# A change to a kernel

A Trainium2 kernel in raw Bass. Each change is traced through the code before it is run; then its result is given, and at the end why.

## The inputs

From the reference program:

~~~python
D_MODEL = 1024
BATCH = 1
SEQ = 256
DEPTH = 1
HEAD_DIM = 64
N_HEADS_MIX = 8
BRANCH_WIDTH = N_HEADS_MIX * HEAD_DIM
N_BRANCHES = 3
IDX_HEADS = 16
IDX_DIM = 64
TOPK_MAX = 256
Q_BLOCK = 128
D_FF = 4 * D_MODEL
LN_EPS = 1e-5
DEEPNORM_ALPHA = (2.0 * DEPTH) ** 0.25
DEEPNORM_BETA = (8.0 * DEPTH) ** -0.25
FORGET_BIAS_MEAN = 3.0
IN_SIZES = (
    BRANCH_WIDTH, BRANCH_WIDTH, BRANCH_WIDTH,
    IDX_HEADS * IDX_DIM, IDX_DIM, IDX_HEADS,
    BRANCH_WIDTH, BRANCH_WIDTH, BRANCH_WIDTH,
    N_HEADS_MIX,
    BRANCH_WIDTH, BRANCH_WIDTH, BRANCH_WIDTH,
    N_BRANCHES * D_MODEL,
)
V_SECTIONS = (2, 8, 12)
IN_COLS = sum(IN_SIZES)
CHUNK = 64
EPS = 1e-6
HG_HEADS = 8
HG_DK = 128
HG_DV = D_MODEL // HG_HEADS
HG_WIDTH_K = HG_HEADS * HG_DK
HG_WIDTH_V = HG_HEADS * HG_DV
GDN_QK_HEADS = 8
GDN_V_HEADS = 16
GDN_DK = 128
GDN_DV = 128
GDN_WIDTH_K = GDN_QK_HEADS * GDN_DK
GDN_WIDTH_V = GDN_V_HEADS * GDN_DV
CONV_K = 4
D_FF_2 = 2816
IN_WIDTH = sum(IN_SIZES_2)
def setup_inputs(seed=0):
    out = dict(first_inputs(seed))
    for name, value in second_inputs(seed + 1).items():
        if name != "x":
            out[name + "_2"] = value
    return out
def setup_inputs(seed=0):
    import zlib
    import numpy as np
    out = dict(_drawn_inputs(seed))
    spreads = {}
    factors = {'b_forget': 59.528,
     'hgrn_lb_logits_2': 3.314,
     'hgrn_out_norm_2': 4.25,
     'gdn_out_norm_2': 3.673,
     'ffn2_norm_2': 3.152}
    for name, (base, spread) in spreads.items():
        noise = np.random.default_rng([zlib.crc32(name.encode()), seed]).standard_normal(out[name].shape)
        drawn = base * np.exp(spread * noise) if base else spread * noise
        out[name] = __import__('jax').numpy.asarray(drawn.astype(out[name].dtype))
    for name, factor in factors.items():
        out[name] = (out[name] * factor).astype(out[name].dtype)
    return out
~~~

## The kernel

This version passes the check below. Parts that the changes do not touch are left out, as marked.

~~~python
from contextlib import ExitStack
import concourse.bass as bass
from concourse import mybir
ALU = mybir.AluOpType
ACT = mybir.ActivationFunctionType
AX_X = mybir.AxisListType.X
F32 = mybir.dt.float32
F32R = mybir.dt.float32r
I32 = mybir.dt.int32
ds = bass.ds
P = 128
T = 256
TT = T // P
D = 1024
KT = D // P
HD = 64
NH = 8
# ... lines 18 to 25 left out
CHUNK = KT * CW
RING = 3
# ... lines 28 to 33 left out
SIZES = (BW, BW, BW, IDXH * HD, HD, IDXH, BW, BW, BW, NH, BW, BW, BW, 3 * D)
# ... lines 35 to 48 left out
FIRST = {name: sum(n for _, n in SECTIONS[:i]) for i, (name, _) in enumerate(SECTIONS)}
CHUNKS = sum(n for _, n in SECTIONS)
# ... lines 51 to 65 left out
def emit(nc, ctx, a, out):
    def sb(name, shape, dt=F32):
        return ctx.enter_context(nc.sbuf_tensor(name, shape, dt))
    def sem(name):
        return ctx.enter_context(nc.semaphore(name))
# ... lines 71 to 76 left out
    xb_hi, xb_lo = xb[:, 0, :, :], xb[:, 1, :, :]
    res = sb("res", [P, TT, D])
    ident = sb("ident", [P, P])
    ones = sb("ones", [P, P])
    tri = sb("tri", [P, P])
    below = sb("below", [P, P])
# ... lines 83 to 95 left out
    def grid(ap, **sizes):
        names = " ".join(sizes)
        return ap.rearrange(f"p ({names}) -> p {names}", **sizes)
    carve = Carver()
# ... lines 100 to 106 stand in the diff
    bfor = carve(NH)
    fgx = grid(carve(TT * NH), i=TT, h=NH)
    fgn = grid(carve(TT * NH), i=TT, h=NH)
    log_f = grid(carve(TT * NH), i=TT, h=NH)
    c_f = grid(carve(TT * NH), i=TT, h=NH)
    score = carve(3 * P)
    selb = carve(3 * P)
    top8 = grid(carve(16), i=2, n=8)
    qs_t, ks_t, qa_t, ka_t, qf_t, kf_t = (carve(T) for _ in range(6))
    wi_t = qs_t
    vfs = grid(carve(TT * T), i=TT, c=T)
    va = grid(carve(TT * BW), i=TT, c=BW)
    va_p = grid(carve(TT * P), i=TT, c=P)
    log_a = grid(carve(6 * P), e=2, k=3 * P)
# ... lines 121 to 129 stand in the diff
    rinv = [grid(carve(4), i=2, e=2) for _ in range(2)]
    spare = Carver()
    spare.at = ARENA - 2560
# ... lines 133 to 135 left out
    late.at = 24 * T + 64
# ... lines 137 to 145 left out
    keep.at = ARENA - 320
# ... lines 147 to 157 left out
    hq, hk, hf, hb = (mix(T) for _ in range(4))
# ... lines 159 to 186 left out
    vn0, vn1 = (grid(mix(2 * P), e=2, c=P) for _ in range(2))
# ... lines 188 to 190 left out
    zd = grid(mix(2 * P), i=TT, e=2, c=HD)
    yc = vn0
    ntc = grid(vn1.rearrange("p e c -> p (e c)"), i=TT, e=2, c=HD)
    xc, n21 = (grid(mix(2 * P), i=TT, e=2, c=HD) for _ in range(2))
# ... lines 195 to 198 left out
    M = ctx.enter_context(nc.psum_tensor("M", [P, 6, 512], F32))
# ... lines 200 to 203 left out
    def crossed(ap, apart, l):
        a = ap.ap
        return bass.AP(ap.tensor, ap.offset, [list(a[0]), [apart, TT], [2 << l, HD >> l], [1, 1 << l]])
# ... lines 207 to 210 left out
    def x_half(i, h):
        return M[:, 2 * i + h, :].rearrange("p (k t) -> p k t", t=P)
    def quad(ap, side):
# ... lines 214 to 219 stand in the diff
    par_loaded = sem("par_loaded")
    rows_loaded = sem("rows_loaded")
    gains_loaded = sem("gains_loaded")
# ... lines 223 to 232 left out
    lo_ready = sem("lo_ready")
    gemm_done = sem("gemm_done")
    evac = [sem(f"evac{b}") for b in range(2)]
# ... lines 236 to 248 stand in the diff
    prob_ready = [sem("proba_ready"), sem("probf_ready")]
    pt_done = [sem("pta_done"), sem("ptf_done")]
    pt_ready = [sem("pta_ready"), sem("ptf_ready")]
# ... lines 252 to 255 left out
        sem(n) for n in ("branch_used", "mrg_ready", "mh_ready", "ml_ready"))
    var_ready = sem("var_ready")
    ffr_ready, hh_ready, h_ready, ff_squared = (
        sem(n) for n in ("ffr_ready", "hh_ready", "h_ready", "ff_squared"))
# ... lines 260 to 263 left out
        sem(n) for n in ("ab_ready", "abln_ready", "g_ready", "gsum_done", "lb_exp"))
    hpv_done, hsq_ready, hss_done, hrs_ready, hfin, lt2_ready, qk_ready = (
        sem(n) for n in ("hpv_done", "hsq_ready", "hss_done", "hrs_ready", "hfin", "lt2_ready", "qk_ready"))
    eh_ready, lnf_ready, dd_ready, lev_exp, wl_ready, lev_done, sc_used, tok_done, tok_ready = (
        sem(n) for n in ("eh_ready", "lnf_ready", "dd_ready", "lev_exp", "wl_ready", "lev_done", "sc_used", "tok_done",
                         "tok_ready"))
    conv_ready, tap_ready, sq_ready, ss_done, rs_ready, vt_done, v_ready, gbc_ready, gam_done, lt_pre, lt_ready = (
        sem(n) for n in ("conv_ready", "tap_ready", "sq_ready", "ss_done", "rs_ready", "vt_done", "v_ready",
                         "gbc_ready", "gam_done", "lt_pre", "lt_ready"))
    qn_ready, kq_done, y0_ready, t_done, t_ready, ffn_step = (
        sem(n) for n in ("qn_ready", "kq_done", "y0_ready", "t_done", "t_ready", "ffn_step"))
    zz_done, zc_ready, ww_done, wt_done, xx_ready, yy_ready, yt_done, xc_ready, ntc_ready = (
        sem(n) for n in ("zz_done", "zc_ready", "ww_done", "wt_done", "xx_ready", "yy_ready", "yt_done", "xc_ready",
                         "ntc_ready"))
    vn0_done, vn0_ready, cross_done, r1_ready, vn1_done, vn1_ready, go_done = (
        sem(n) for n in ("vn0_done", "vn0_ready", "cross_done", "r1_ready", "vn1_done", "vn1_ready", "go_done"))
    gsq_ready, gss_done, grs_ready, ogh_ready, ogl_ready = (
        sem(n) for n in ("gsq_ready", "gss_done", "grs_ready", "ogh_ready", "ogl_ready"))
    gate_tanh, gate2_tanh = sem("gate_tanh"), sem("gate2_tanh")
    ohh_ready, ohl_ready, ym_ready, ymh_ready, yml_ready = (
        sem(n) for n in ("ohh_ready", "ohl_ready", "ym_ready", "ymh_ready", "yml_ready"))
# ... lines 285 to 307 left out
    def _(sp):
# ... lines 309 to 336 left out
        for lo_, col, n in ((0, O_KI, HD), (HD, O_KI, HD + IDXH), (P + IDXH, O_FG, NH)):
# ... lines 338 to 348 left out
        c0 = FIRST["pairs"]
# ... lines 350 to 354 left out
        c0 = FIRST["branch"]
# ... lines 356 to 379 left out
        c0 = FIRST["ff"]
        load_cols(c0, c0 % RING, w_f1, 0)
        sp.wait_ge(ml_ready, 2)
        for row, name in ((gain1, "ffn1_norm_2"), (gain_mix, "mix_norm_2")):
# ... lines 384 to 409 left out
        c0 = FIRST["heads"]
        with sp.Fori(0, GH) as h:
            for j, (left, right, step) in enumerate(((O_GQ, O_GK, P), (O_GV, O_GV + P, CW), (O_HQ, O_HF, P),
                                                     (O_GTH, O_GTG, P))):
                load_two(c0 + j + h * 6, (c0 + j) % RING, w_in2, left + h * step, right + h * step)
            for part in range(2):
                load_tok(c0 + 4 + part + h * 6, (c0 + 4 + part) % RING, part, h)
# ... lines 417 to 440 left out
    def _(pool):
        b = [0]
        def done(ins):
            b[0] += 1
            ins.then_inc(built, 1)
        def settle():
            pool.wait_ge(built, b[0])
        def blocks02(ap):
            return ap.rearrange("p (b c) -> p b c", b=3)[:, 0:3:2, :]
        done(nc.gpsimd.memset(ident[:], 0.0))
        done(nc.gpsimd.memset(ones[:], 1.0))
        settle()
        done(nc.gpsimd.affine_select(out=ident[:], in_=ident[:], pattern=[[-1, P]], compare_op=ALU.not_equal,
                                     fill=1.0, base=0, channel_multiplier=1))
        done(nc.gpsimd.memset(tri[:], 1.0))
        done(nc.gpsimd.memset(below[:], 1.0))
        done(nc.gpsimd.memset(caus, 0.0))
        done(nc.gpsimd.memset(strict, 1.0))
        done(nc.gpsimd.memset(eps[:, 0:1], LN_EPS))
        done(nc.gpsimd.memset(eps[:, 1:2], RMS_EPS))
        for h in range(NH):
            done(nc.gpsimd.memset(slopes[:, h:h + 1], -(2.0 ** (-8.0 * (h + 1) / NH))))
        done(nc.gpsimd.memset(lmask, 0.0))
        done(nc.gpsimd.memset(lmask_t, 0.0))
        settle()
        done(nc.gpsimd.affine_select(out=tri[:], in_=tri[:], pattern=[[1, P]], compare_op=ALU.is_ge,
                                     fill=0.0, base=0, channel_multiplier=-1))
        done(nc.gpsimd.affine_select(out=below[:], in_=below[:], pattern=[[-1, P]], compare_op=ALU.is_gt,
# ... lines 469 to 476 stand in the diff
                            allow_small_or_imprecise_dtypes=True))
        def level(l):
# ... lines 479 to 482 left out
            for view, base in ((right, 0), (left, -sz)):
                done(nc.gpsimd.memset(view, 1.0))
                settle()
                done(nc.gpsimd.affine_select(out=view, in_=view, pattern=[[-2 * sz, nb], [0, sz]],
                                             compare_op=ALU.is_ge, fill=0.0, base=base, channel_multiplier=1))
                settle()
                done(nc.gpsimd.affine_select(out=view, in_=view, pattern=[[2 * sz, nb], [0, sz]],
                                             compare_op=ALU.is_ge, fill=0.0, base=sz - 1 - base, channel_multiplier=-1))
        for l in range(LEVELS):
            level(l)
        for n in range(1, 3):
# ... lines 494 to 500 stand in the diff
        def settle():
            nc.scalar.drain()
        def split(base, i=0, step=0):
            slot, c = base % RING, base + i * step
            if isinstance(c, int) and c >= CHUNKS:
                return
            act.wait_ge(w_loaded[slot], loads(base) + i * (loads(base + step) - loads(base)))
            if base >= RING:
                act.wait_ge(gemm_done, c - RING + 1)
            if isinstance(c, int) and c == 0:
                nc.scalar.activation(small_cols(w_hi), small_cols(w_raw), ACT.Copy).then_inc(hi_ready, 1)
            else:
                nc.scalar.activation(w_hi[:, slot, :], w_raw[:, slot, :], ACT.Copy).then_inc(hi_ready, 1)
        def split_part(base, h, i, step):
            slot = base % RING
            act.wait_ge(w_loaded[slot], loads(base) + i * (loads(base + step) - loads(base)))
            act.wait_ge(gemm_done, base + i * step - RING + 1)
            part = slice(CHUNK // 2 * h, CHUNK // 2 * (h + 1))
            ins = nc.scalar.activation(w_hi[:, slot, part], w_raw[:, slot, part], ACT.Copy)
            if h == 1:
                ins.then_inc(hi_ready, 1)
        def split_half(c, h):
# ... lines 523 to 525 left out
            part = slice(CHUNK // 2 * h, CHUNK // 2 * (h + 1))
            ins = nc.scalar.activation(w_hi[:, slot, part], w_raw[:, slot, part], ACT.Copy)
            if h == 1:
                ins.then_inc(hi_ready, 1)
        def x_hi(n):
            for i in range(TT):
                for h in range(2):
                    act.wait_ge(xt_done, 4 * n + 2 * i + h + 1)
                    nc.scalar.activation(xa_hi[:, 4 * h:4 * h + 4, P * i:P * i + P], x_half(i, h), ACT.Copy).then_inc(xh_ready, 1)
        def log_exp_set():
            nc.scalar.add_instruction(mybir.InstLoadActFuncSet(
                name=nc.get_next_instruction_name(), engine=mybir.EngineType.Activation, act_func_set_id=LOG_EXP_SET))
        log_exp_set()
        x_hi(0)
# ... lines 540 to 546 stand in the diff
        settle()
        nc.scalar.activation(fgn, fgn, ACT.Ln, bias=1.0).then_inc(fln_ready, 1)
        def relu_dots(u):
# ... lines 550 to 553 left out
        def gate_copy(c, bank, tile):
            act.wait_ge(gemm_done, c + 1)
            nc.scalar.activation(gates[:, ds(tile, 2), :].rearrange("p n t -> p (n t)"), G[:, bank, :],
                                 ACT.Copy).then_inc(evac[bank], 1)
# ... lines 558 to 563 left out
        c0 = FIRST["pairs"]
        def softmax_exp(n, lg, p):
            act.wait_ge(max_ready[n], p + 1)
            for e in range(2):
                for i, (lo_, hi_) in enumerate(((0, P), (P, 3 * P))):
# ... lines 569 to 571 left out
        def pt_copy(n, bank, dst, p):
            act.wait_ge(pt_done[n], p + 1)
            nc.scalar.activation(dst, M[:, bank:bank + 2, 0:3 * P], ACT.Copy).then_inc(pt_ready[n], 1)
        def o_hi(n, bank, p):
            act.wait_ge(o_done[n], p + 1)
            nc.scalar.activation(xb_hi[:, ds(4 * n + p, 1), :].rearrange("p k t -> p (k t)"),
                                 M[:, bank, 0:T], ACT.Copy).then_inc(oh_ready[n], 1)
        with act.Fori(0, PAIRS) as p:
# ... lines 580 to 591 stand in the diff
            nc.scalar.activation(st2, st2, ACT.Exp).then_inc(ex_ready, 1)
            pt_copy(0, 0, pt_a, p)
            softmax_exp(1, log_fo, p)
# ... lines 595 to 602 left out
        c0 = FIRST["branch"]
        with act.Fori(0, 2) as half:
            for i in range(3):
                own = gates[:, ds(8 * i + half * 4, 4), :].rearrange("p n t -> p (n t)")
                nc.scalar.activation(own, own, ACT.Tanh, scale=0.5).then_inc(gate_tanh, 1)
                split(c0 + i + RING, half, 3)
            act.wait_ge(mrg_ready, half + 1)
            nc.scalar.activation(xa_hi[:, ds(half * 4, 4), :].rearrange("p k t -> p (k t)"), mrg,
                                 ACT.Copy, scale=0.5).then_inc(mh_ready, 1)
        log_exp_set()
        c0 = FIRST["wout"]
# ... lines 614 to 620 left out
        def ln_scale(n):
            act.wait_ge(ln_centred, n)
            settle()
            nc.scalar.activation(tmp[:, 0, :], tmp[:, 0, :], ACT.Copy, scale=stat[:, 34:35]).then_inc(ln_scaled, 1)
        act.wait_ge(built, BUILT_MASKS)
# ... lines 626 to 634 left out
        def ff_hi(g):
            r = g % 3
            act.wait_ge(ff_squared, g + 1)
            nc.scalar.activation(xb_hi[:, 2 * r:2 * r + 2, :].rearrange("p k t -> p (k t)"), ffs[:, r, :],
                                 ACT.Copy).then_inc(hh_ready, 1)
        c0 = FIRST["ff"]
# ... lines 641 to 673 left out
        def ffn(c0, h0):
            def hidden(c, i, step, n, k, tile, last=False):
# ... lines 676 to 682 left out
                nc.scalar.activation(xb_hi[:, tile, :], ffn_h[:, n, :], ACT.Copy).then_inc(hh_ready, 1)
# ... lines 684 to 708 left out
        c0 = FIRST["ffn1"]
# ... lines 710 to 728 left out
        c0 = FIRST["heads"]
        def head(i, gemm, main):
# ... lines 731 to 737 left out
            def raw_copy(j):
# ... lines 739 to 741 left out
                nc.scalar.activation(raw[:, 2 * j:2 * j + 2, 4:4 + T], G[:, 1 - j, :].rearrange("p (n t) -> p n t", n=2),
                                     ACT.Copy).then_inc(evac[1 - j], 1)
# ... lines 744 to 780 left out
            def o_hi(n, k0, k1):
# ... lines 782 to 784 left out
                nc.scalar.activation(xa_hi[:, k0:k1, :], o_h[:, k0:k1, :], ACT.Copy).then_inc(ohh_ready, 1)
            def y_copy(l):
# ... lines 787 to 789 left out
                if l == 0:
                    nc.scalar.activation(yc.rearrange("p i c -> p (i c)"), M[:, 5, 0:T], ACT.Copy).then_inc(yy_ready, 1)
                elif l < LEVELS - 2:
                    nc.scalar.activation(halved(yc.rearrange("p i c -> p (i c)"), l, 1), halved(M[:, 5, 0:T], l, 1),
                                         ACT.Copy).then_inc(yy_ready, 1)
                else:
                    nc.scalar.activation(yc[:, :, HD:P], M[:, 5, 0:T].rearrange("p (i c) -> p i c", i=TT)[:, :, HD:P],
                                         ACT.Copy).then_inc(yy_ready, 1)
# ... lines 798 to 819 left out
            if main:
                act.wait_ge(gemm_done, c0 + i * 6)
                nc.scalar.activation(tok[:, 1, :], M[:, 0, :], ACT.Copy).then_inc(tok_ready, 1)
# ... lines 823 to 867 left out
            if main:
                act.wait_ge(evac[1], EV_HEADS[1] + 3 + (i - 1) * 3)
                nc.scalar.activation(tok[:, :, P:512], tok[:, :, P:512], ACT.Silu)
                own = gates2[:, ds(i - 1, 1), :, :].rearrange("p n b t -> p (n b t)")
                nc.scalar.activation(own, own, ACT.Tanh, scale=0.5).then_inc(gate2_tanh, 1)
# ... lines 873 to 907 left out
            if gemm:
                act.wait_ge(vt_done, i + 1)
                nc.scalar.activation(vsd, M[:, 2, :].rearrange("p (i e c) -> p i e c", i=TT, e=2), ACT.Copy).then_inc(v_ready, 1)
# ... lines 911 to 930 left out
            if gemm:
# ... lines 932 to 937 left out
                nc.scalar.activation(xi, x0, ACT.Copy).then_inc(t_ready, 1)
# ... lines 939 to 943 left out
                nc.scalar.activation(n21, nt[:, :, :, HD:P], ACT.Copy)
# ... lines 945 to 950 left out
        for u in range(4):
            act.wait_ge(ym_ready, 2 * u + 2)
            nc.scalar.activation(xa_hi[:, 2 * u:2 * u + 2, :], o_h[:, 2 * u:2 * u + 2, :], ACT.Copy).then_inc(ymh_ready, 1)
            split(FIRST["wout2"] - 4 + u + RING)
        c0 = FIRST["wout2"]
# ... lines 956 to 968 left out
    def _(dve):
# ... lines 970 to 972 left out
        def low_of(dst, src, hi):
            return v.tensor_tensor(dst, src, hi.bitcast(F32), ALU.subtract)
        def w_low(base, i=0, step=0):
            slot, c = base % RING, base + i * step
            if isinstance(c, int) and c >= CHUNKS:
                return
            dve.wait_ge(hi_ready, c + 1)
            low_of(w_lo[:, slot, :], w_raw[:, slot, :], w_hi[:, slot, :]).then_inc(lo_ready, 1)
        def w_low_half(base, h, i=0, step=0):
            slot = base % RING
            dve.wait_ge(hi_ready, base + i * step + 1)
            part = slice(CHUNK // 2 * h, CHUNK // 2 * (h + 1))
            ins = low_of(w_lo[:, slot, part], w_raw[:, slot, part], w_hi[:, slot, part])
            if h == 1:
                ins.then_inc(lo_ready, 1)
        def x_low_half(n, h):
            for i in range(TT):
                dve.wait_ge(xh_ready, 4 * n + 2 * i + h + 1)
                low_of(xa_lo[:, 4 * h:4 * h + 4, P * i:P * i + P], x_half(i, h),
# ... lines 992 to 997 left out
        low_of(small_cols(w_lo), small_cols(w_raw), small_cols(w_hi)).then_inc(lo_ready, 1)
# ... lines 999 to 1004 left out
        w_low(1)
        w_low(2)
# ... lines 1007 to 1009 left out
        w_low(3)
        qi_copy(0)
        dve.wait_ge(wi_done, 1)
        v.tensor_copy(wi, M[:, 4, 0:TT * SMALL].rearrange("p (i h) -> p i h", i=TT))
        settle()
# ... lines 1015 to 1021 stand in the diff
                h = 4 * u + e
                for i, (lo_, hi_) in enumerate(((0, P), (P, 3 * P))):
                    if h == 0:
                        ins = v.tensor_scalar(score[:, lo_:hi_], relu_d[:, e, lo_:hi_], wi[:, i, h:h + 1], None, ALU.mult)
                    else:
                        ins = v.scalar_tensor_tensor(out=score[:, lo_:hi_], in0=relu_d[:, e, lo_:hi_],
                                                     scalar=wi[:, i, h:h + 1], in1=score[:, lo_:hi_],
                                                     op0=ALU.mult, op1=ALU.add)
# ... lines 1030 to 1032 left out
        def va_copy(u):
            c = FIRST["va"] + u
            dve.wait_ge(gemm_done, c + 1)
# ... lines 1036 to 1048 stand in the diff
        qi_copy(3)
        w_low(7)
        add_scores(2)
        va_copy(0)
        w_low(8)
        add_scores(3)
        va_copy(1)
        w_low(9)
        dve.wait_ge(built, BUILT_MASKS)
        v.tensor_tensor(score, score, caus, ALU.add)
        settle()
        tiles = ((0, P), (P, 3 * P))
        for r in range(TOPK // 8):
            if r in (1, 4, 7):
                w_low(10 + (r - 1) // 3)
            for i, (lo_, hi_) in enumerate(tiles):
                v.max(out=top8[:, i, :], in_=score[:, lo_:hi_])
            settle()
            for i, (lo_, hi_) in enumerate(tiles):
# ... lines 1068 to 1070 left out
        v.tensor_scalar(selb, score, TAKEN / 2, NEG, ALU.is_gt, ALU.mult)
        settle()
        v.tensor_tensor(selb, selb, caus, ALU.add)
        settle()
        c0 = FIRST["pairs"]
        w_low(13)
        def pair_copy(j, p, q_t, k_t):
            dve.wait_ge(gemm_done, c0 + j + 1 + p * 6)
            bank = (c0 + j) % 2
            v.tensor_scalar(q_t, G[:, bank, 0:T], HD ** -0.5, None, ALU.mult)
# ... lines 1081 to 1085 left out
        def normalise(n, lg, p):
# ... lines 1087 to 1089 left out
            for e in range(2):
                for i, (lo_, hi_) in enumerate(tiles):
                    ins = v.tensor_scalar(lg[:, e, lo_:hi_], lg[:, e, lo_:hi_], rinv[n][:, i, e:e + 1], None, ALU.mult)
            ins.then_inc(prob_ready[n], 1)
        def o_low(n, bank, p):
            dve.wait_ge(oh_ready[n], p + 1)
            low_of(xb_lo[:, ds(4 * n + p, 1), :].rearrange("p k t -> p (k t)"), M[:, bank, 0:T],
                   xb_hi[:, ds(4 * n + p, 1), :].rearrange("p k t -> p (k t)")).then_inc(ol_ready[n], 1)
        def both(ap):
# ... lines 1099 to 1104 stand in the diff
            pair_copy(0, p, qs_t, ks_t)
            w_low(c0 + 0 + RING, p, 6)
            for e in range(2):
                v.scalar_tensor_tensor(out=log_a[:, e, :], in0=dist, scalar=slopes[:, ds(p * 2 + e, 1)], in1=selb,
                                       op0=ALU.mult, op1=ALU.add)
# ... lines 1110 to 1120 stand in the diff
            v.tensor_tensor(log_fo[:, :, P:3 * P], both(caus[:, P:3 * P]), M[:, 2:4, 0:T], ALU.subtract
# ... lines 1122 to 1136 stand in the diff
                    v.scalar_tensor_tensor(out=log_fo[:, e, lo_:hi_], in0=M[:, 2 + e, lo_:hi_], scalar=cq[:, i, e:e + 1],
# ... lines 1138 to 1144 stand in the diff
            o_low(0, 0, p)
            w_low(c0 + 5 + RING, p, 6)
            o_low(1, 2, p)
        settle()
        c0 = FIRST["branch"]
        with dve.Fori(0, 2) as half:
            for i in range(3):
# ... lines 1152 to 1155 left out
                if i == 0:
                    v.scalar_tensor_tensor(out=mrg, in0=sg, scalar=1.0, in1=up, op0=ALU.add, op1=ALU.mult
                                           ).then_inc(branch_used, 1)
                else:
                    v.scalar_tensor_tensor(out=mrg2, in0=sg, scalar=1.0, in1=up, op0=ALU.add, op1=ALU.mult
                                           ).then_inc(branch_used, 1)
                    settle()
                    ins = v.tensor_tensor(mrg, mrg, mrg2, ALU.add)
# ... lines 1164 to 1166 left out
                w_low(c0 + i + RING, half, 3)
            dve.wait_ge(mh_ready, half + 1)
            v.scalar_tensor_tensor(out=xa_lo[:, ds(half * 4, 4), :].rearrange("p k t -> p (k t)"), in0=mrg, scalar=0.5,
                                   in1=xa_hi[:, ds(half * 4, 4), :].rearrange("p k t -> p (k t)").bitcast(F32),
                                   op0=ALU.mult, op1=ALU.subtract).then_inc(ml_ready, 1)
            settle()
        halves = ((0, 512), (512, D))
        def residual(i, lo_, hi_, scale_x, scale_y):
# ... lines 1175 to 1177 left out
            return v.scalar_tensor_tensor(out=x, in0=left, scalar=scale, in1=right, op0=ALU.mult, op1=ALU.add)
        def layer_norm(n, c):
            bn = stat[:, 0:24].rearrange("p (i h s) -> p i h s", i=TT, h=2)
            mv = stat[:, 24:28].rearrange("p (i s) -> p i s", i=TT)
            def centred(i, lo_, hi_):
                return v.scalar_tensor_tensor(out=tmp[:, i, lo_:hi_], in0=res[:, i, lo_:hi_], scalar=mv[:, i, 0:1],
                                              in1=rows[:, 0, lo_:hi_], op0=ALU.subtract, op1=ALU.mult)
# ... lines 1185 to 1188 left out
            for h, (lo_, hi_) in enumerate(halves):
# ... lines 1190 to 1194 left out
            for h, (lo_, hi_) in enumerate(halves):
# ... lines 1196 to 1205 left out
            for h, (lo_, hi_) in enumerate(halves):
# ... lines 1207 to 1210 left out
                v.scalar_tensor_tensor(out=res[:, 1, lo_:hi_], in0=tmp[:, 1, lo_:hi_], scalar=stat[:, 35:36],
                                       in1=rows[:, 1, lo_:hi_], op0=ALU.mult, op1=ALU.add
                                       ).then_inc(half_normed if h == 0 else normed1, 1)
            settle()
        c0 = FIRST["wout"]
        for c in range(c0, c0 + 2):
            w_low(c + RING)
# ... lines 1218 to 1224 left out
        for n, lo_, hi_ in ((0, 0, GH), (1, GH, 2 * GH)):
# ... lines 1226 to 1230 left out
        v.tensor_tensor(lb1, vec[:, V_LB0:V_LB0 + GH], vec[:, V_LB1:V_LB1 + GH], ALU.subtract).then_inc(vec_ready, 1)
        def ff_square(c, g):
# ... lines 1233 to 1248 left out
            low_of(xb_lo[:, 2 * r:2 * r + 2, :].rearrange("p k t -> p (k t)"), ffs[:, r, :],
                   xb_hi[:, 2 * r:2 * r + 2, :].rearrange("p k t -> p (k t)")).then_inc(h_ready, 1)
        c0 = FIRST["ff"]
# ... lines 1252 to 1284 left out
        def ffn(c0, h0):
            def hidden(c, i, step, n, tile, k, last=False):
# ... lines 1287 to 1291 left out
                else:
                    dve.wait_ge(gemm_done, c + 1 + i * step)
                    gate, value = wide_bank(n, 0), wide_bank(n, 1)
                    v.tensor_reduce(ffn_s[:, n, :], gate.rearrange("p (h t) -> p t h", h=2), AX_X, ALU.add).then_inc(ffn_step, 1)
                    v.tensor_reduce(ffn_h[:, n, :], value.rearrange("p (h t) -> p t h", h=2), AX_X, ALU.add).then_inc(evac[n], 1)
# ... lines 1297 to 1300 left out
                low_of(xb_lo[:, tile, :], ffn_h[:, n, :], xb_hi[:, tile, :]).then_inc(h_ready, 1)
# ... lines 1302 to 1320 left out
        c0 = FIRST["ff"]
        w_low(c0 + 30 + RING)
        w_low(c0 + 31 + RING)
        c0 = FIRST["ffn1"]
# ... lines 1325 to 1359 left out
        c0 = FIRST["heads"]
# ... lines 1361 to 1377 left out
        def delta_out_low(i):
            dve.wait_ge(ogh_ready, i)
            gain_low(xb_lo[:, ds(i * 2 - 2, 2), :].rearrange("p k t -> p (k t)"), M[:, 4, :], V_GN,
                     xb_hi[:, ds(i * 2 - 2, 2), :].rearrange("p k t -> p (k t)")).then_inc(ogl_ready, 1)
        def m4(b):
            return M[:, b, :].rearrange("p (i e c) -> p i e c", i=TT, e=2)
        def head(i, gemm, main):
# ... lines 1385 to 1400 left out
            def middle(l):
# ... lines 1402 to 1409 left out
                v.tensor_tensor(dd[:, l % 2, :].rearrange("p (n s) -> p n s", s=2 * sz), blocks,
                                blocks[:, :, sz - 1:sz].to_broadcast([P, P // sz, 2 * sz]), ALU.subtract).then_inc(dd_ready, 1)
# ... lines 1412 to 1458 left out
            def o_low(k, k0, k1):
                dve.wait_ge(ohh_ready, k)
                low_of(xa_lo[:, k0:k1, :], o_h[:, k0:k1, :], xa_hi[:, k0:k1, :]).then_inc(ohl_ready, 1)
# ... lines 1462 to 1619 left out
        def sum_low(u):
            dve.wait_ge(ymh_ready, u + 1)
            low_of(xa_lo[:, 2 * u:2 * u + 2, :], o_h[:, 2 * u:2 * u + 2, :], xa_hi[:, 2 * u:2 * u + 2, :]).then_inc(yml_ready, 1)
        dve.wait_ge(gate2_tanh, GH)
        for n in range(4):
            dve.wait_ge(gemm_done, FIRST["yh"] + n + 1)
            for tile in (2 * n, 2 * n + 1):
                v.scalar_tensor_tensor(out=o_h[:, tile, :], in0=gates2[:, tile, 0, :], scalar=1.0, in1=yh_bank(tile),
                                       op0=ALU.add, op1=ALU.mult).then_inc(evac[tile % 2] if n % 2 == 0 else yh_used, 1)
# ... lines 1629 to 1633 left out
        for n in range(8):
            dve.wait_ge(gemm_done, FIRST["yg"] + n + 1)
            v.tensor_reduce(hrs, G[:, n % 2, :].rearrange("p (h t) -> p t h", h=2), AX_X, ALU.add).then_inc(evac[n % 2], 1)
# ... lines 1637 to 1639 left out
            v.tensor_tensor(o_h[:, n, :], o_h[:, n, :], hrs, ALU.add).then_inc(ym_ready, 1)
# ... lines 1641 to 1645 left out
        c0 = FIRST["wout2"]
# ... lines 1647 to 1656 left out
    def _(pe):
        mm = nc.tensor.matmul
# ... lines 1659 to 1678 left out
        def first_gemm(slot, bank, n, groups=2):
# ... lines 1680 to 1692 left out
        def col_gemm(slot, bank, widths=(P, P), between=None):
# ... lines 1694 to 1744 left out
        def spin(count):
            for _ in range(count):
# ... lines 1747 to 1762 left out
        for _ in range(7):
            mm(M[:, 4, 0:P], ident[:], ident[:], start=True, stop=True)
        pe.wait_ge(xl_ready, 4)
        def high_first(c, bank, widths=(P, P)):
            wh, wl = cols(w_hi, c % RING), cols(w_lo, c % RING)
            pe.wait_ge(hi_ready, c + 1)
            for j, n in enumerate(widths):
# ... lines 1770 to 1786 left out
        def dots(u):
# ... lines 1788 to 1791 left out
            for e in range(4):
                lo_ = HD * (e % 2)
                q = qi_t[lo_:lo_ + HD, u % 2, T * (e // 2):T * (e // 2) + T]
                k = ki_t[lo_:lo_ + HD, :]
# ... lines 1796 to 1800 left out
        for i in range(TT):
            ins = nc.tensor.transpose(M[:, 4, SMALL * i:SMALL * i + SMALL], wi_t[0:SMALL, P * i:P * i + P],
                                      ident[0:SMALL, 0:SMALL])
# ... lines 1804 to 1810 stand in the diff
        mm(M[:, 5, NH:2 * NH], tri[:], log_f[:, 1, :], start=False, stop=True).then_inc(cum_done, 1)
        static_chunk(3, col_gemm)
        dots(1)
# ... lines 1814 to 1816 left out
        dots(3)
        static_chunk(6, tok_gemm)
        for c in range(FIRST["gates"], FIRST["pairs"]):
# ... lines 1820 to 1826 stand in the diff
            gemm((c0 + j) % RING, G[:, (c0 + j) % 2, :])
        def copied(j, p):
            pe.wait_ge(evac[(c0 + j) % 2], (c0 + j) // 2 + 1 + p * 3)
        def scores(n, bank, q, k, p):
            for e in range(2):
                lo_ = HD * e
                mm(M[:, bank + e, 0:P], q[lo_:lo_ + HD, 0:P], k[lo_:lo_ + HD, 0:P], start=True, stop=True)
                ins = mm(M[:, bank + e, P:3 * P], q[lo_:lo_ + HD, P:T], k[lo_:lo_ + HD, :], start=True, stop=True)
# ... lines 1835 to 1838 left out
                for b in range(3):
                    ins = nc.tensor.transpose(M[:, bank + e, P * b:P * b + P], lg[:, e, P * b:P * b + P], ident[:])
            ins.then_inc(pt_done[n], 1)
# ... lines 1842 to 1849 stand in the diff
            pair_chunk(1, p, col_gemm)
            copied(0, p)
# ... lines 1852 to 1859 stand in the diff
            for e in range(2):
                for b in range(TT):
                    ins = nc.tensor.transpose(M[:, 2 + e, P * b:P * b + P], cq[:, b, e:e + 1].to_broadcast([P, P]), ident[:])
            ins.then_inc(ck_done, 1)
            pair_chunk(2, p, col_gemm)
            copied(1, p)
# ... lines 1866 to 1880 stand in the diff
            values(0, 0, va_p[:, 0, :], va_p[:, 1, :], pt_a)
            pe.wait_ge(stick_ready, p + 1)
            copied(3, p)
            values(2, 4, vfs[:, 0, P:T], vfs[:, 1, P:T], st2)
# ... lines 1885 to 1887 left out
        c0 = FIRST["branch"]
        for n in range(6):
# ... lines 1890 to 1897 left out
            for j in range(4):
                for k in range(4):
                    ins = three(M[:, 2 * i + j // 2, T * (j % 2):T * (j % 2) + T],
                                (wh[:, k, P * j:P * j + P], wl[:, k, P * j:P * j + P]),
                                (xb_hi[:, 4 * i + k, :], xb_lo[:, 4 * i + k, :]), k == 0, k == 3)
            ins.then_inc(gemm_done, 1)
        c0 = FIRST["wout"]
# ... lines 1905 to 1918 left out
        c0 = FIRST["ff"]
        for g in range(FF_STEPS):
# ... lines 1921 to 1929 left out
            if 0 < g < FF_STEPS - 1:
                weights_ready(c + 1)
                pe.wait_ge(h_ready, g)
                row_gemm((c + 1) % RING, x_rows(xb_hi, xb_lo, 2 * ((g - 1) % 3)), g == 1)
# ... lines 1934 to 1939 left out
        last_rows(c % RING, x_rows(xb_hi, xb_lo, 4), (c + 1) % RING, x_rows(xb_hi, xb_lo, 0), last_ff2)
        def ffn(c0, ev, h0, n_x):
            def up(c, i, step, n, turn, last=False):
                weights_ready(c + i * step)
# ... lines 1944 to 1950 left out
            def down(c, i, step, r, g, first):
                weights_ready(c + i * step)
# ... lines 1953 to 1988 left out
        def sums_of_g():
# ... lines 1990 to 1992 left out
            mm(M[:, 4, 2 * VH:3 * VH], ones[:], gdec[:, 0, :], start=True, stop=True).then_inc(gsum_done, 1)
        c0 = FIRST["heads"]
# ... lines 1995 to 2031 left out
        def head(i, gemm, main):
            def token_quarter(n):
                part, b, k0 = n // 4, n % 4 // 2, 2 * (n % 2)
# ... lines 2035 to 2196 left out
            if gemm:
                pe.wait_ge(sq_ready, i + 1)
                mm(M[:, 2, :], ones[:], eg[:, 0:2 * T], start=True, stop=True).then_inc(ss_done, 1)
# ... lines 2200 to 2271 left out
        c0 = FIRST["wout2"]
# ... lines 2273 to 2304 left out
~~~

## The check

Each version is built for the chip and then run in the instruction-level simulator with its race detector on. The run must end, and the outputs must be finite and agree with the reference within bounds. A version can fail by a data race, a semaphore race, a deadlock, NaN or inf, wrong values, a read of memory that it has not written, or a refusal by the build. The simulator fills memory that was never written with NaN and refuses most reads of bytes that still belong to an earlier tile. The race detector takes semaphore waits and drains, with what follows from them, as order. Queue order serves between TensorE's matmuls and transposes, except in the row-tile case below; on another engine it does not order a compute instruction's write after an earlier compute instruction's read, whatever the distance. It also counts as data races, when nothing orders them, two engines on one PSUM bank and 32-partition quadrant, reads included; two matmuls from different row tiles of one tiling mode into one bank and quadrant; and two Pool instructions in which different Q7 cores both read or both write the same 16 partitions, the cores being counted from each operand's start partition. A wait on an engine's compute instruction covers its earlier compute instructions. Most reads of SBUF or PSUM bytes last written under another tensor's name are refused, padding included.

## Change 1, to the kernel above

~~~diff
--- before.py
+++ after.py
@@ -100,7 +100,7 @@
     gates = grid(carve(24 * T), n=24, t=T)
     dist = carve(3 * P)
     caus = carve(3 * P)
-    strict = carve(3 * P)
+    strict = carve(6 * P)
     slopes = carve(NH)
     ki_t = carve(T)
     wi = grid(carve(TT * SMALL), i=TT, h=SMALL)
@@ -121,9 +121,9 @@
     pt_a = grid(carve(6 * P), e=2, k=3 * P)
     log_fo = grid(carve(6 * P), e=2, k=3 * P)
     pt_f = grid(carve(6 * P), e=2, k=3 * P)
-    st1 = grid(carve(6 * P), e=2, k=3 * P)
-    st2 = grid(carve(6 * P), e=2, k=3 * P)
-    st3 = grid(carve(6 * P), e=2, k=3 * P)
+    st1, st2, st3 = (carve(6 * P) for _ in range(3))
+    st3_hi, st3_lo = (part[:, 12:15, :].rearrange("p k t -> p (k t)") for part in (xb_hi, xb_lo))
+    below_r, ones_r = xb_hi[:, 15, 0:P], xb_hi[:, 15, P:T]
     cq = grid(carve(TT * 2), i=TT, e=2)
     nmx = [grid(carve(4), i=2, e=2) for _ in range(2)]
     rsum = [grid(carve(4), i=2, e=2) for _ in range(2)]
@@ -214,6 +214,9 @@
         return ap[HD * side:HD * side + HD, :, :, HD * side:HD * side + HD].rearrange("p i e c -> p (i e) c")
     def kept(ap, side):
         return ap[HD * side:HD * side + HD, :, :, :].rearrange("p i e c -> p (i e) c")
+    def stick_part(ap, b):
+        return ap[:, 0:2 * T] if b == 0 else ap[:, 2 * T:6 * P]
+    stick_banks = M[:, 4:6, :].rearrange("p b c -> p (b c)")[:, 0:6 * P]
     def yh_bank(tile):
         return (G[:, 0, 0:T], G[:, 1, 0:T], M[:, 2, 0:T], M[:, 0, 0:T])[tile % 4]
     x_loaded = [sem(f"x_loaded{i}") for i in range(TT)]
@@ -236,13 +239,13 @@
     built = sem("built")
     xt_done, xh_ready, xl_ready = sem("xt_done"), sem("xh_ready"), sem("xl_ready")
     dots_done, relu_ready, relu_used = sem("dots_done"), sem("relu_ready"), sem("relu_used")
-    fg_ready, fln_ready, logf_ready, cum_done, c_ready = (
-        sem(n) for n in ("fg_ready", "fln_ready", "logf_ready", "cum_done", "c_ready"))
+    forget_step, fln_ready, cum_done = (sem(n) for n in ("forget_step", "fln_ready", "cum_done"))
     va_ready = sem("va_ready")
     wi_done, ab_copied, ab_done = sem("wi_done"), sem("ab_copied"), sem("ab_done")
     fbc_ready, ck_done, mck_ready = sem("fbc_ready"), sem("ck_done"), sem("mck_ready")
-    z_done, sp_ready, lom_ready, later_done, lb_ready, ex_ready, stick_ready = (
-        sem(n) for n in ("z_done", "sp_ready", "lom_ready", "later_done", "lb_ready", "ex_ready", "stick_ready"))
+    z_done, sp_ready, lom_ready, lomh_ready, loml_ready, later_done, lb_ready, ex_ready, stick_ready = (
+        sem(n) for n in ("z_done", "sp_ready", "lom_ready", "lomh_ready", "loml_ready", "later_done", "lb_ready", "ex_ready",
+                         "stick_ready"))
     sc_done = [sem("sa_done"), sem("sf_done")]
     max_ready = [sem("maxa_ready"), sem("maxf_ready")]
     exp_ready = [sem("expa_ready"), sem("expf_ready")]
@@ -469,8 +472,10 @@
                                      fill=0.0, base=0, channel_multiplier=1))
         done(nc.gpsimd.affine_select(out=blocks02(caus), in_=blocks02(caus), pattern=[[0, 2], [-1, P]],
                                      compare_op=ALU.is_ge, fill=NEG, base=0, channel_multiplier=1))
-        done(nc.gpsimd.affine_select(out=blocks02(strict), in_=blocks02(strict), pattern=[[0, 2], [1, P]],
-                                     compare_op=ALU.is_gt, fill=0.0, base=0, channel_multiplier=-1))
+        for first, step in ((0, 2), (4, 1)):
+            diagonal = strict.rearrange("p (b c) -> p b c", c=P)[:, first:first + step + 1:step, :]
+            done(nc.gpsimd.affine_select(out=diagonal, in_=diagonal, pattern=[[0, 2], [1, P]],
+                                         compare_op=ALU.is_gt, fill=0.0, base=0, channel_multiplier=-1))
         done(nc.gpsimd.iota(dist[:, 0:P], pattern=[[-1, P]], base=0, channel_multiplier=1,
                             allow_small_or_imprecise_dtypes=True))
         done(nc.gpsimd.iota(dist[:, P:3 * P], pattern=[[-1, T]], base=P, channel_multiplier=1,
@@ -494,7 +499,7 @@
             pool.wait_ge(ln_scaled, n)
             nc.gpsimd.tensor_tensor(res[:, 0, :], tmp[:, 0, :], rows[:, 1, :], ALU.add).then_inc(normed0, 1)
     BUILT_ID = 3
-    BUILT_MASKS = 2 + 1 + 6 + NH + 2 + 6
+    BUILT_MASKS = 2 + 1 + 6 + NH + 2 + 7
     BUILT_ALL = BUILT_MASKS + 7 * 6
     @block.scalar
     def _(act):
@@ -540,7 +545,7 @@
         split(0)
         for c in range(1, RING + 1):
             split(c)
-        act.wait_ge(fg_ready, 1)
+        act.wait_ge(forget_step, 1)
         nc.scalar.activation(fgn, fgx, ACT.Abs)
         settle()
         nc.scalar.activation(fgn, fgn, ACT.Exp, scale=-1.0)
@@ -580,12 +585,14 @@
             split(c0 + 0 + RING, p, 6)
             split(c0 + 1 + RING, p, 6)
             act.wait_ge(z_done, p + 1)
-            nc.scalar.activation(st1, M[:, 4:6, 0:3 * P], ACT.Abs)
+            nc.scalar.activation(st1, stick_banks, ACT.Abs)
             settle()
             nc.scalar.activation(st1, st1, ACT.Exp, scale=-1.0)
             settle()
             nc.scalar.activation(st1, st1, ACT.Ln, bias=1.0).then_inc(sp_ready, 1)
             split(c0 + 2 + RING, p, 6)
+            act.wait_ge(lom_ready, p + 1)
+            nc.scalar.activation(st3_hi, st3, ACT.Copy).then_inc(lomh_ready, 1)
             softmax_exp(0, log_a, p)
             split(c0 + 3 + RING, p, 6)
             act.wait_ge(lb_ready, p + 1)
@@ -1015,7 +1022,7 @@
         dve.wait_ge(par_loaded, 16)
         v.tensor_tensor(fgx, wi[:, :, IDXH:SMALL], bfor.unsqueeze(1).to_broadcast([P, TT, NH]), ALU.add)
         settle()
-        v.tensor_scalar(log_f, fgx, 0.0, None, ALU.min).then_inc(fg_ready, 1)
+        v.tensor_scalar(log_f, fgx, 0.0, None, ALU.min).then_inc(forget_step, 1)
         def add_scores(u):
             dve.wait_ge(relu_ready, u + 1)
             for e in range(4):
@@ -1036,13 +1043,13 @@
             v.tensor_copy(va[:, :, CW * u:CW * u + CW], G[:, c % 2, :].rearrange("p (i c) -> p i c", i=TT)
                           ).then_inc(evac[c % 2], 1)
         dve.wait_ge(fln_ready, 1)
-        v.tensor_tensor(log_f, log_f, fgn, ALU.subtract).then_inc(logf_ready, 1)
+        v.tensor_tensor(log_f, log_f, fgn, ALU.subtract).then_inc(forget_step, 1)
         w_low(4)
         qi_copy(1)
         w_low(5)
         add_scores(0)
         dve.wait_ge(cum_done, 1)
-        v.tensor_copy(c_f, M[:, 5, 0:TT * NH].rearrange("p (i h) -> p i h", i=TT)).then_inc(c_ready, 1)
+        v.tensor_copy(c_f, M[:, 5, 0:TT * NH].rearrange("p (i h) -> p i h", i=TT)).then_inc(forget_step, 1)
         qi_copy(2)
         w_low(6)
         add_scores(1)
@@ -1099,6 +1106,8 @@
             return ap.unsqueeze(1).to_broadcast([P, 2, ap.shape[-1]])
         for n in range(3):
             dve.sem_inc(ol_ready[n], 1)
+        v.tensor_copy(below_r, below[:])
+        v.tensor_copy(ones_r, ones[:])
         with dve.Fori(0, PAIRS) as p:
             v.tensor_copy(cq, c_f[:, :, ds(p * 2, 2)]).then_inc(fbc_ready, 1)
             v.tensor_copy(va_p, va[:, :, ds(p * P, P)]).then_inc(va_ready, 1)
@@ -1110,11 +1119,11 @@
             pair_copy(1, p, qa_t, ka_t)
             w_low(c0 + 1 + RING, p, 6)
             dve.wait_ge(sp_ready, p + 1)
-            z = M[:, 4:6, 0:3 * P]
+            z = stick_banks
             v.scalar_tensor_tensor(out=st1, in0=z, scalar=0.0, in1=st1, op0=ALU.max, op1=ALU.add)
             settle()
             v.tensor_tensor(st2, z, st1, ALU.subtract)
-            v.scalar_tensor_tensor(out=st3, in0=st1, scalar=-1.0, in1=both(strict), op0=ALU.mult, op1=ALU.mult
+            v.scalar_tensor_tensor(out=st3, in0=st1, scalar=-1.0, in1=strict, op0=ALU.mult, op1=ALU.mult
                                    ).then_inc(lom_ready, 1)
             dve.wait_ge(ck_done, p + 1)
             v.tensor_tensor(log_fo[:, :, 0:P], both(caus[:, 0:P]), M[:, 2:4, 0:P], ALU.subtract)
@@ -1122,15 +1131,16 @@
                             ).then_inc(mck_ready, 1)
             pair_copy(2, p, qf_t, kf_t)
             w_low(c0 + 2 + RING, p, 6)
+            dve.wait_ge(lomh_ready, p + 1)
+            low_of(st3_lo, st3, st3_hi).then_inc(loml_ready, 1)
             dve.wait_ge(sc_done[0], p + 1)
             v.tensor_tensor(log_a, M[:, 0:2, 0:3 * P], log_a, ALU.add)
             row_max(0, log_a)
             dve.wait_ge(gemm_done, c0 + 4 + p * 6)
             v.tensor_copy(vfs, G[:, (c0 + 3) % 2, :].rearrange("p (i c) -> p i c", i=TT)).then_inc(evac[(c0 + 3) % 2], 1)
             normalise(0, log_a, p)
-            w_low(c0 + 3 + RING, p, 6)
             dve.wait_ge(later_done, p + 1)
-            v.tensor_tensor(st2, M[:, 4:6, 0:3 * P], st2, ALU.add).then_inc(lb_ready, 1)
+            v.tensor_tensor(st2, stick_banks, st2, ALU.add).then_inc(lb_ready, 1)
             dve.wait_ge(sc_done[1], p + 1)
             for e in range(2):
                 for i, (lo_, hi_) in enumerate(tiles):
@@ -1138,7 +1148,8 @@
                                            in1=log_fo[:, e, lo_:hi_], op0=ALU.add, op1=ALU.add)
             row_max(1, log_fo)
             dve.wait_ge(ex_ready, p + 1)
-            v.tensor_tensor(st2, st2, both(strict), ALU.mult).then_inc(stick_ready, 1)
+            v.tensor_tensor(st2, st2, strict, ALU.mult).then_inc(stick_ready, 1)
+            w_low(c0 + 3 + RING, p, 6)
             normalise(1, log_fo, p)
             w_low(c0 + 4 + RING, p, 6)
             o_low(2, 4, p)
@@ -1804,7 +1815,7 @@
         ins.then_inc(wi_done, 1)
         static_chunk(2, col_gemm)
         dots(0)
-        pe.wait_ge(logf_ready, 1)
+        pe.wait_ge(forget_step, 2)
         pe.wait_ge(built, BUILT_MASKS)
         mm(M[:, 5, 0:NH], tri[:], log_f[:, 0, :], start=True, stop=True)
         mm(M[:, 5, NH:2 * NH], ones[:], log_f[:, 0, :], start=True, stop=False)
@@ -1820,7 +1831,7 @@
             static_chunk(c, col_gemm)
         c0 = FIRST["pairs"]
         pe.wait_ge(relu_ready, 4)
-        pe.wait_ge(c_ready, 1)
+        pe.wait_ge(forget_step, 3)
         def pair_chunk(j, p, gemm):
             weights_ready(c0 + j + p * 6)
             pe.wait_ge(evac[(c0 + j) % 2], (c0 + j) // 2 + p * 3)
@@ -1842,8 +1853,9 @@
         def values(n, bank, v0, v1, pt):
             for e in range(2):
                 o = M[HD * e:HD * e + HD, bank, 0:T]
-                mm(o, v0[:, HD * e:HD * e + HD], pt[:, e, 0:T], start=True, stop=False)
-                ins = mm(o[:, P:T], v1[:, HD * e:HD * e + HD], pt[:, e, T:3 * P], start=False, stop=True)
+                pt0, pt1 = (pt[:, T * e:T * e + T], pt[:, 2 * T + P * e:2 * T + P * e + P]) if n == 2 else (pt[:, e, 0:T], pt[:, e, T:3 * P])
+                mm(o, v0[:, HD * e:HD * e + HD], pt0, start=True, stop=False)
+                ins = mm(o[:, P:T], v1[:, HD * e:HD * e + HD], pt1, start=False, stop=True)
             ins.then_inc(o_done[n], 1)
         with pe.Fori(0, PAIRS) as p:
             pair_chunk(0, p, col_gemm)
@@ -1852,8 +1864,8 @@
             pe.wait_ge(ol_ready[2], p + 1)
             for e in range(2):
                 lo_ = HD * e
-                mm(M[:, 4 + e, 0:T], ks_t[lo_:lo_ + HD, 0:P], qs_t[lo_:lo_ + HD, :], start=True, stop=True)
-                ins = mm(M[:, 4 + e, T:3 * P], ks_t[lo_:lo_ + HD, P:T], qs_t[lo_:lo_ + HD, P:T], start=True, stop=True)
+                mm(M[:, 4, T * e:T * e + T], ks_t[lo_:lo_ + HD, 0:P], qs_t[lo_:lo_ + HD, :], start=True, stop=True)
+                ins = mm(M[:, 5, P * e:P * e + P], ks_t[lo_:lo_ + HD, P:T], qs_t[lo_:lo_ + HD, P:T], start=True, stop=True)
             ins.then_inc(z_done, 1)
             pe.wait_ge(fbc_ready, p + 1)
             pe.wait_ge(ol_ready[1], p + 1)
@@ -1866,15 +1878,17 @@
             pe.wait_ge(ol_ready[0], p + 1)
             scores(0, 0, qa_t, ka_t, p)
             pair_chunk(3, p, tok_gemm)
-            pe.wait_ge(lom_ready, p + 1)
-            for e in range(2):
-                mm(M[:, 4 + e, 0:T], below[:], st3[:, e, 0:T], start=True, stop=False)
-                mm(M[:, 4 + e, P:T], ones[:], st3[:, e, T:3 * P], start=False, stop=True)
-                ins = mm(M[:, 4 + e, T:3 * P], below[:], st3[:, e, T:3 * P], start=True, stop=True)
-            ins.then_inc(later_done, 1)
             copied(2, p)
             pe.wait_ge(mck_ready, p + 1)
             scores(1, 2, qf_t, kf_t, p)
+            pe.wait_ge(loml_ready, p + 1)
+            for n, part in enumerate((st3_hi, st3_lo)):
+                own, after = stick_part(part, 0), stick_part(part, 1)
+                mm(M[:, 4, :], below_r, own, start=n == 0, stop=False)
+                mm(M[:, 4, :].rearrange("p (e t) -> p e t", e=2)[:, :, P:T], ones_r, after.rearrange("p (e t) -> p e t", e=2),
+                   start=False, stop=n == 1)
+                ins = mm(M[:, 5, 0:T], below_r, after, start=n == 0, stop=n == 1)
+            ins.then_inc(later_done, 1)
             pair_chunk(4, p, lambda slot, bank: col_gemm(slot, bank, between=lambda: prob_t(0, 0, log_a, p)))
             pe.wait_ge(pt_ready[0], p + 1)
             pe.wait_ge(va_ready, p + 1)
~~~

### Trace

1. The diff, hunk by hunk.
 - `strict` grows from 3P to 6P floats in the arena.
 - `st1`, `st2`, `st3` become flat `[P, 768]`. New views: `st3_hi`/`st3_lo` on tiles 12-14 of `xb_hi`/`xb_lo`, and `below_r`/`ones_r` on `xb_hi` tile 15.
 - `stick_banks` views PSUM banks 4 and 5 of `M` as one run of 768 columns; `stick_part` cuts a flat view into columns 0:512 and 512:768.
 - Semaphores: `fg_ready`, `logf_ready`, `c_ready` merge into `forget_step`; `lomh_ready` and `loml_ready` are new.
 - Pool: two selects for `strict`; `BUILT_MASKS` gains one.
 - ACT: waits on `forget_step`, reads `stick_banks`, writes `st3_hi`.
 - DVE: three `forget_step` increments, copies of `below` and `ones`, `st3_lo`, `w_low(c0 + 3 + RING)` moved later.
 - PE: waits renamed; `values` takes packed slices for n == 2; the z matmuls are packed into banks 4 and 5; the later-sum matmuls use float32r pairs and follow `scores(1, ...)`.

2. Arena growth is 384 floats, 1536 bytes per partition. `ARENA` and the `Carver` checks are left out, so no total can be formed. The printed carves from `gates` through `rinv` now come to about 17,580 floats. `spare.at = ARENA - 2560` overlays some of them in an earlier phase, and its contents are left out. No finding.

3. Mask counts. The Pool increments are 2 memsets, 1 select, 6 memsets, NH slopes, 2 lmask memsets, then tri, below, caus, strict twice and two iotas, which is 7. That equals `2 + 1 + 6 + NH + 2 + 7`. The slices are `0:3:2`, blocks 0 and 2, and `4:6:1`, blocks 4 and 5. In the packed layout, blocks 0-1 are e=0 rows of key tile 0, blocks 2-3 the same for e=1, and 4 and 5 are the key-tile-1 diagonals. The diagonals are 0, 2, 4, 5. The mask matches; the two selects touch disjoint bytes after `settle()`.

4. Can `forget_step` be met by the wrong increment? All three increments are on DVE. The second follows `dve.wait_ge(fln_ready, 1)`, which ACT raises only after its wait for 1. The third follows `dve.wait_ge(cum_done, 1)`, which PE raises after its wait for 2. Values 1, 2, 3 therefore come in one order, and each wait has one meaning. Closed.

5. Who writes the new `xb` views? `o_hi` writes `ds(4 * n + p, 1)`, tiles 0 to 11 for n in 0..2 and p in 0..3, and the branch reads `4 * i + k`, also 0 to 11. Tiles 12-15 exist, because `delta_out_low` reaches `i * 2 - 2` up to 14 with two tiles. `below_r` and `ones_r` are written by DVE before the loop, and DVE has already waited on `built` for `BUILT_MASKS`. PE reads them after `loml_ready`, a later DVE increment, which covers the earlier copies.

6. The hi/lo handshake, trip p. DVE writes `st3` and raises `lom_ready`; ACT waits p+1, writes `st3_hi` and raises `lomh_ready`; DVE waits p+1, writes `st3_lo` and raises `loml_ready`; PE waits p+1. For trip p+1, DVE has waited `later_done` p+1, so PE's reads of both halves are over; ACT's new write follows a new `lom_ready`, which follows that wait. Closed.

7. Deadlock? PE now runs `scores(1, 2, ...)` before the later sums. It needs `mck_ready` and the copy of chunk 2, both of which DVE issues before `dve.wait_ge(lomh_ready, p + 1)`. ACT's `split(c0 + 2 + RING)` needs chunk 2's gemm, which precedes those matmuls. The moved `w_low(c0 + 3 + RING)` prepares c0 + 6, first needed at the next trip's chunk 0; nothing between `later_done` and `stick_ready` needs it. No cycle in the printed lines.

8. The later sums. For n = 0, `below_r` writes all 512 columns of bank 4 with `start=True`; the strided `ones_r` product adds into columns P:T of each e; n = 1 adds to both. Bank 5 starts at n = 0 and adds at n = 1. One start per bank precedes all its accumulation. Both operands span 128 partitions, a single row tile. Values are right: 0 and 1 are exact in float32r, and hi plus lo restores `st3` closely.

9. `values` for n == 2 takes `pt[:, T * e:T * e + T]` and `pt[:, 2 * T + P * e:...]`. These match the packing of z: bank 4 holds e=0 at 0:256 and e=1 at 256:512, bank 5 holds 0:128 and 128:256. The elementwise instructions over 768 flat columns agree with it, and engine reads across two banks are ordinary.

10. The z matmuls. The new lines are `mm(M[:, 4, T * e:T * e + T], ks_t[lo_:lo_ + HD, 0:P], qs_t[lo_:lo_ + HD, :], ...)` and `mm(M[:, 5, P * e:P * e + P], ks_t[lo_:lo_ + HD, P:T], ...)` with `lo_ = HD * e`.
 - e = 0: operands on partitions 0-63, row tile 0 of 64 rows; outputs bank 4 columns 0:256, then bank 5 columns 0:128, partitions 0-127.
 - e = 1: operands on partitions 64-127, row tile 64; outputs bank 4 columns 256:512, then bank 5 columns 128:256, partitions 0-127.
 Does the second `start=True` hurt e = 0? It clears bits only, and e = 0 has no later accumulation in that group, so the data stands.

11. Are the two row tiles ordered on the shared banks? The old lines wrote `M[:, 4 + e, ...]`: e = 0 only bank 4, e = 1 only bank 5. Now both row tiles write all four quadrants of bank 4, and both write bank 5. The shape is the same, K = 64 with 128 output columns, hence one tiling mode. Between them stand only PE instructions; no wait or drain occurs inside the `for e` loop, and `z_done` is raised after the last. The PSUM page of the Trainium skill says different row tiles may not access one PSUM bank at the same time and that software must synchronise them, with a collision or silently wrong sums otherwise. Disjoint columns do not help, since the rule goes by bank and quadrant. Queue order is not accepted across row tiles by the stated detector. The fault is certain: it occurs at trip p = 0, with e = 0 and e = 1 on bank 4, then again on bank 5.

12. Comparison with neighbours: `scores` keeps `M[:, bank + e, ...]`, one bank per row tile. `values` uses different output quadrants and full-height operands. Only the packed z pair mixes row tiles in a bank.

13. Weighing. Masks, merged semaphores, handshakes, layouts and float32r sums close on printed lines; arena space cannot be formed. The one certain fault is the packed z pair, met in the first pair trip on every schedule, before any output exists. The forecast is a data race reported between two TensorE matmuls of different row tiles writing bank 4.

Verdict before the run: it fails with a data race (chance of passing: 5 in 100).

### Result

The version failed with a data race.

~~~text
PsumBankConflict: PSUM bank conflict (core 0): PE WRITE(M) and the earlier PE WRITE(M) both use PSUM bank 6, partitions 0-31, and nothing orders them: the earlier instruction is PE instruction #685 and engine PE is only synchronized with PE instructions through #636. PSUM collision: two Tensor Engine matmuls from different row tiles (stationary operands at SBUF partitions 0 and 64, tiling mode 64x128) write the same PSUM bank quadrant (partitions 0-127 and 0-127) without ordering. The PE array runs different row tiles of one tiling mode concurrently; on trn2 this is NRT error 1004 (PSUM_COLLISION) at 4 or more fp32 columns per matmul and silently wrong sums at 1-2 columns.
Prior Instruction I-4737 :  PE Matmult wait:S[osl_ready]>=R[PE_tmp_4734] out=[dt.float32@M_set+2048:[[3072, 128], [1, 256]]] in=[dt.float32@arena_set+8848:[[17800, 64], [1, 256]], dt.float32@arena_set+9104:[[17800, 64], [1, 128]]] start_tensor_calc=True stop_tensor_calc=True tile_size=(64, 128) tile_position=(0, 0) 
Current Instruction I-4739 :  PE Matmult out=[dt.float32@M_set+2304:[[3072, 128], [1, 256]]] in=[dt.float32@arena_set+1148048:[[17800, 64], [1, 256]], dt.float32@arena_set+1148304:[[17800, 64], [1, 128]]] start_tensor_calc=True stop_tensor_calc=True tile_size=(64, 128) tile_position=(64, 0) 
~~~

## Trying a fix

Step 11 found it. The message's bank 6 is bank 4 of `M`: I-4737 (row tile 0, `M` offset 2048) and I-4739 (row tile 64, offset 2304) are the first z matmuls of e = 0 and e = 1, with PE synchronised only through #636.

~~~diff
--- before.py
+++ after.py
@@ -585,5 +585,5 @@
             split(c0 + 0 + RING, p, 6)
             split(c0 + 1 + RING, p, 6)
-            act.wait_ge(z_done, p + 1)
+            act.wait_ge(z_done, p * 2 + 2)
             nc.scalar.activation(st1, stick_banks, ACT.Abs)
             settle()
@@ -1867,5 +1867,7 @@
                 mm(M[:, 4, T * e:T * e + T], ks_t[lo_:lo_ + HD, 0:P], qs_t[lo_:lo_ + HD, :], start=True, stop=True)
                 ins = mm(M[:, 5, P * e:P * e + P], ks_t[lo_:lo_ + HD, P:T], qs_t[lo_:lo_ + HD, P:T], start=True, stop=True)
-            ins.then_inc(z_done, 1)
+                ins.then_inc(z_done, 1)
+                if e == 0:
+                    pe.wait_ge(z_done, p * 2 + 1)
             pe.wait_ge(fbc_ready, p + 1)
             pe.wait_ge(ol_ready[1], p + 1)
~~~

PE now waits for the last e = 0 matmul before e = 1 writes bank 4 or 5, so both pairs of row tiles are ordered and the packed layout stays. `z_done` rises by two a trip; PE waits for 2p + 1 and ACT for 2p + 2, and e = 1 increments after PE's wait. The wait needs only earlier PE work, so it closes no cycle. The remaining risk is a fault hidden later, in the float32r sums or the arena's left-out lines. Chance of passing: 87 in 100.

The patched version passed the check.

The run confirms that the wait on `z_done` orders the two row tiles on banks 4 and 5, and that no second fault that the check can see stood behind them; it was not run on a chip. The patch cures the fault and keeps the packed layout. It gives up the overlap of the e = 0 and e = 1 matmuls. Left-out lines could have held another wait on `z_done`; none made the check fail.

## Why change 1 failed

The deciding rule is the message's, and the PSUM page of the Trainium skill states it too: different row tiles may not access one bank and quadrant at once, and software must order them. Disjoint columns give no excuse. Before the change, `M[:, 4 + e, ...]` gave each row tile its own bank, so queue order was enough.

The same page reports error 1004, or silently wrong sums, for colliding row tiles, so a chip run of the failing version is exposed.

The trace in hindsight. Step 11 decided it, with step 10 giving the partitions and columns.

Step 2 left the arena total open. Its 17,580 floats recount correctly, and the message's partition stride of 17800 puts them inside the arena; `qs_t` at 8848 and `ks_t` at 9104 agree with the count. Step 12's statement that only the z pair mixes row tiles goes beyond the print, since the output lines of `dots` are left out. The failing run stopped at the z pair; the patched version ran to the end and passed, which bears out steps 6 and 8, on the handshake and the float32r sums, within the check.

To carry over. When matmul outputs are packed more tightly into PSUM banks, check the start partition of each stationary operand: half-height operands at partitions 0 and 64 are different row tiles, and in one tiling mode need separate banks or quadrants, or an order other than queue order.
